# A change to a kernel

A Trainium2 kernel in raw Bass. Each change is traced through the code before it is run; then its result is given, and at the end why.

## The inputs

From the reference program:

~~~python
D_MODEL = 1024
BATCH = 1
SEQ = 256
DEPTH = 2
MIX = D_MODEL
A_WIDTH = MIX // 2
M_WIDTH = MIX - A_WIDTH
A_HEADS = 4
A_DH = A_WIDTH // (2 * A_HEADS)
A_DV = 2 * A_DH
M_HEADS = 4
M_DH = M_WIDTH // M_HEADS
CONV_K = 4
CHUNK = 64
Q_BLOCK = 128
N_BUCKETS = 32
MAX_DIST = 128
D_FF = (7 * D_MODEL) // 2
N_EXPERTS = 8
TOP_K = 2
EPS = 1e-6
IN_SIZES = (A_WIDTH, A_WIDTH, A_WIDTH, M_WIDTH, M_WIDTH, M_WIDTH, M_WIDTH, M_HEADS, M_HEADS)
IN_W = sum(IN_SIZES)
IN_SPLITS = tuple(int(s) for s in np.cumsum(IN_SIZES)[:-1])
kernel_name = "hymba_diffattn_mlstm_moe_trunk"
F32 = jnp.float32
_drawn_inputs = setup_inputs
def setup_inputs(seed: int = 0) -> dict:
    key = jax.random.key(seed)
    ks = jax.random.split(key, 24)
    n_dense = (DEPTH + 1) // 2
    n_moe = DEPTH // 2
    D = D_MODEL
    nrm = jax.random.normal
    gate_b = jnp.stack([
        0.1 * nrm(ks[8], (DEPTH, M_HEADS), F32),
        jnp.linspace(3.0, 6.0, M_HEADS, dtype=F32)[None, :] + 0.1 * nrm(ks[9], (DEPTH, M_HEADS), F32),
    ], axis=1)
    return {
        "x": nrm(ks[0], (BATCH, SEQ, D), F32),
        "c": nrm(ks[1], (BATCH, D), F32),
        "rel_bias": 0.5 * nrm(ks[2], (N_BUCKETS, A_HEADS), F32),
        "ada_w": 0.5 * D ** -0.5 * nrm(ks[3], (DEPTH, D, 6 * D), F32),
        "ada_b": 0.02 * nrm(ks[4], (DEPTH, 6 * D), F32),
        "norm_g": 1.0 + 0.05 * nrm(ks[5], (DEPTH, 4, D), F32),
        "w_in": D ** -0.5 * nrm(ks[6], (DEPTH, D, IN_W), F32),
        "gate_b": gate_b,
        "conv_w": CONV_K ** -0.5 * nrm(ks[10], (DEPTH, CONV_K, 2 * M_WIDTH), F32),
        "conv_b": 0.02 * nrm(ks[11], (DEPTH, 2 * M_WIDTH), F32),
        "lam_vec": 0.1 * nrm(ks[12], (DEPTH, 4, A_DH), F32),
        "attn_norm_g": 1.0 + 0.05 * nrm(ks[13], (DEPTH, A_DV), F32),
        "mlstm_norm_g": 1.0 + 0.05 * nrm(ks[14], (DEPTH, M_WIDTH), F32),
        "w_out": MIX ** -0.5 * nrm(ks[15], (DEPTH, MIX, D), F32),
        "ffn_w1": D ** -0.5 * nrm(ks[16], (n_dense, D, D_FF), F32),
        "ffn_w3": D ** -0.5 * nrm(ks[17], (n_dense, D, D_FF), F32),
        "ffn_w2": D_FF ** -0.5 * nrm(ks[18], (n_dense, D_FF, D), F32),
        "router_w": D ** -0.5 * nrm(ks[19], (n_moe, D, N_EXPERTS), F32),
        "moe_w1": D ** -0.5 * nrm(ks[20], (n_moe, N_EXPERTS, D, D_FF), F32),
        "moe_w3": D ** -0.5 * nrm(ks[21], (n_moe, N_EXPERTS, D, D_FF), F32),
        "moe_w2": D_FF ** -0.5 * nrm(ks[22], (n_moe, N_EXPERTS, D_FF, D), F32),
    }
def setup_inputs(seed=0):
    import zlib
    import numpy as np
    out = dict(_drawn_inputs(seed))
    spreads = {}
    factors = {'conv_b': 5.485}
    for name, (base, spread) in spreads.items():
        noise = np.random.default_rng([zlib.crc32(name.encode()), seed]).standard_normal(out[name].shape)
        drawn = base * np.exp(spread * noise) if base else spread * noise
        out[name] = jnp.asarray(drawn.astype(out[name].dtype))
    for name, factor in factors.items():
        out[name] = (out[name] * factor).astype(out[name].dtype)
    return out
~~~

## The kernel

This version passes the check below. Parts that the changes do not touch are left out, as marked.

~~~python
import math
from contextlib import ExitStack
import numpy as np
import concourse.bass as bass
from concourse import mybir
F32 = mybir.dt.float32
F32R = mybir.dt.float32r
I32 = mybir.dt.int32
U32 = mybir.dt.uint32
ACT = mybir.ActivationFunctionType
ALU = mybir.AluOpType
AX = mybir.AxisListType.X
P = 128
S = 256
NT = S // P
D = 1024
# ... lines 17 to 22 left out
NC = 512
# ... lines 24 to 31 left out
GROUPS = [("gate", 0), ("up", 0)]
for _c in range(1, NCH):
    GROUPS += [("gate", _c), ("up", _c), ("down", _c - 1)]
GROUPS += [("down", NCH - 1)]
PASS_Q = 4 * len(GROUPS)
LAST_Q = {g: 4 * i + 3 for i, g in enumerate(GROUPS)}
assert PASS_Q % MOE_RAW == 0 and PASS_Q % SPLIT == 0
def turn_after(c, blocks):
    if c == 0:
        return LAST_Q[("gate", 1)]
    return LAST_Q[("down", c - 1)] - (2 if blocks == 1 else 0)
W_IN = [("mq", 1536), ("mk", 2048), ("mv", 2560), ("mo", 3072), ("aq", 0), ("ak", 512), ("av", 1024)]
# ... lines 44 to 49 left out
ADA_ORDER = [0, 1, 2, 3, 4, 7, 8, 9, 6, 5]
ADA_EARLY = 5
LATE_ADA = [(0, 10), (0, 11)] + [(1, n) for n in range(12)]
# ... lines 53 to 58 stand in the diff
        for q in range(4):
            yield ("ada", 0, n), q
    for l in range(L):
# ... lines 62 to 69 left out
        if l == 0:
            for i in range(len(GROUPS)):
                p = ("ada", *next(late)) if i in LATE_BESIDE else None
                for q in range(4):
                    yield ("ffn", 0, i), q
                    if p is not None:
                        yield p, q
PLAN = list(plan())
RAW_AT, SPLIT_AT = {}, {}
for _p, _q in PLAN:
    RAW_AT[_p, _q] = len(RAW_AT)
    if _p[0] != "ada":
        SPLIT_AT[_p, _q] = len(SPLIT_AT)
# ... lines 83 to 106 left out
def trunk(nc, x, c, rel_bias, ada_w, ada_b, norm_g, w_in, gate_b, conv_w, conv_b, lam_vec, attn_norm_g,
          mlstm_norm_g, w_out, ffn_w1, ffn_w3, ffn_w2, router_w, moe_w1, moe_w3, moe_w2, tables, out):
    with ExitStack() as ctx:
# ... lines 110 to 112 left out
        def sem(name):
            if name not in sems:
                sems[name] = ctx.enter_context(nc.semaphore(name))
            return sems[name]
# ... lines 117 to 123 left out
        xs = sb("xs", [P, NT, D])
        xn = sb("xn", [P, NT, D])
        K = sb("K", [P, 1536])
        grow = sb("grow", [P, 3, D])
# ... lines 128 to 140 left out
        small = sb("small", [P, 64])
        att = sb("att", [P, H, 8])
        area = sb("area", [P, 13568])
        ident, negm, before, iota, ones = (K[:, i * P:(i + 1) * P] for i in range(5))
# ... lines 145 to 169 left out
        acc1 = part(0, len(LATE_ADA), NC)
        pool_w = part(11264, 2, NC)
        ytmp0 = part(6144, D)
        ytmp1 = part(8192, D)
# ... lines 174 to 179 left out
        y_sb = part(0, NT, D)
        ye_sb = part(2048, D)
# ... lines 182 to 200 left out
        PS = ctx.enter_context(nc.psum_tensor("PS", [P, 8, 512], F32))
        scratch = nc.dram_tensor("bias_rows_dram", [H, P, 384], F32)
        def source(p, q):
# ... lines 204 to 206 left out
            if kind == "in":
                at = W_IN[n][1]
# ... lines 209 to 212 left out
        def hidden_source(w1, w3, w2, n, q):
            what, ch = GROUPS[n]
# ... lines 215 to 227 left out
        class Pass:
            def __init__(self, blocks, chunks_before, e=None, round_=0):
                self.blocks, self.e, self.round = blocks, e, round_
                self.chunks_before = chunks_before
            def _v(self, base, per):
                base += per * NE * self.round
                return base if self.e is None else self.e * per + base
            def raw(self, q):
                if self.e is None:
                    return RAW_AT[("ffn", 0, q // 4), q % 4] + 1
                return self._v(RAW_MOE + q + 1, PASS_Q)
            def moe_loaded(self, q):
                return self._v(16 * (q // MOE_RAW + 1), 16 * PASS_Q // MOE_RAW)
            def split(self, q):
                if self.e is None:
                    return SPLIT_AT[("ffn", 0, q // 4), q % 4] + 1
                return self._v(SPLIT_MOE + q + 1, PASS_Q)
            def split_static(self, q):
                return (SPLIT_AT[("ffn", 0, 0), 0] if self.e is None else SPLIT_MOE) + q
            def chunk(self, ch):
# ... lines 248 to 253 stand in the diff
            def gate_bank(self, b):
                return b if self.blocks == 2 else 0
            def up_bank(self, b):
                return 2 + b if self.blocks == 2 else 1
            def turn_bank(self, b):
                return 2 + b if self.blocks == 2 else 7
        dense = Pass(NT, 0)
# ... lines 261 to 268 left out
        def _(sync):
            for r, (p, q) in enumerate(PLAN):
                if r >= RAW:
                    sync.wait_ge(sem("raw_used"), r - RAW + 1)
                wide = p[0] == "ffn" and GROUPS[p[2]][0] == "down"
                sync.dma_start(raw_slot(r, wide), source(p, q)).then_inc(sem(f"raw_loaded{r % RAW}"), 16)
            def expert_load(e, q, free):
                w1, w3, w2 = (w[0, bass.ds(e, 1)].rearrange("o a b -> (o a) b") for w in (moe_w1, moe_w3, moe_w2))
                what = GROUPS[q // 4][0]
                dst = moe_slot(q) if what == "down" else moe_slot(q).rearrange("p (k n) -> p k n", k=2)
                sync.wait_ge(sem("raw_used"), free)
                sync.dma_start(dst, hidden_source(w1, w3, w2, q // 4, q % 4)
                               ).then_inc(sem(f"moe_loaded{q % MOE_RAW}"), 16)
            def moe_round(r):
                base = RAW_MOE + r * NE * PASS_Q
                for q in range(MOE_RAW):
                    if r == 0 and q < RAW:
                        free = RAW_MOE - (RAW_MOE - 1 - q) % RAW
                    elif r == 0:
                        if q == RAW:
                            sync.wait_ge(sem("hT_lo_done"), TURNS)
# ... lines 290 to 305 left out
            for i in range(NT):
                sync.wait_ge(sem("x_final"), i + 1)
                sync.dma_start(out[0, i * P:(i + 1) * P, :], xs[:, i, :]).then_inc(sem("out_stored"), 16)
            sync.wait_ge(sem("out_stored"), 16 * NT)
        @block.gpsimd
        def _(pool):
# ... lines 312 to 317 left out
            def gate_row_loads(l, sub, g, n):
                at = (2 + 3 * sub) * D
                pool.dma_start(grow[:, g, :], ada_b[l, at:at + D].partition_broadcast(P)
                               ).then_inc(sem(f"grow_loaded{2 * l + sub}"), 16)
                pool.dma_start(ngb[:, n, :], norm_g[l, 1 + 2 * sub, :].partition_broadcast(P)
                               ).then_inc(sem(f"grow_loaded{2 * l + sub}"), 16)
# ... lines 324 to 329 left out
            def ada_sums(first, last):
                for i in range(first * KT, last * KT):
# ... lines 332 to 334 left out
                    if k == 0:
                        nc.gpsimd.tensor_scalar(acc, row, cact[:, k:k + 1], None, ALU.mult).then_inc(sem("pool_scaled"), 1)
                        pool.wait_ge(sem("pool_scaled"), i + 1)
                    else:
                        nc.gpsimd.tensor_scalar(row, row, cact[:, k:k + 1], None, ALU.mult).then_inc(sem("pool_scaled"), 1)
                        pool.wait_ge(sem("pool_scaled"), i + 1)
                        nc.gpsimd.tensor_tensor(acc, acc, row, ALU.add).then_inc(sem("pool_added"), 1)
# ... lines 342 to 357 left out
            pool.wait_ge(sem("x_added"), 2)
# ... lines 359 to 361 left out
            pool.wait_ge(sem("hT_lo_done"), 12)
# ... lines 363 to 366 left out
        def _(act):
# ... lines 368 to 377 left out
            ):
                n = src.shape[0]
                act.dma_start(tabs[at:at + n, t, :], src).then_inc(sem("rows_loaded"), 16)
            for i in range(NT):
                act.dma_start(xs[:, i, :], x[0, i * P:(i + 1) * P, :]).then_inc(sem(f"x_loaded{i}"), 16)
            done = [0]
            def after(ins):
                done[0] += 1
                ins.then_inc(sem("act_step"), 1)
                act.wait_ge(sem("act_step"), done[0])
            def hi_quarter(src, w, w_free):
                if w_free is not None:
                    act.wait_ge(sem("w_used"), w_free)
                nc.scalar.activation(w_hi[:, w % SPLIT, :], src, ACT.Copy).then_inc(sem("hi_ready"), 1)
            def plan_quarter(p, q):
                w = SPLIT_AT[p, q]
                r = RAW_AT[p, q]
                act.wait_ge(sem(f"raw_loaded{r % RAW}"), 16 * (r // RAW + 1))
                hi_quarter(raw[:, r % RAW, :], w, w - SPLIT + 1 if w >= SPLIT else None)
            def ahead(p):
                for q in range(AHEAD):
                    plan_quarter(p, q)
# ... lines 400 to 412 stand in the diff
                    act.wait_ge(sem(taken[0]), taken[1])
                for b in range(4):
                    turns[0] += 1
                    t = turns[0]
                    act.wait_ge(sem("turned"), t)
                    if t > 2:
                        act.wait_ge(sem("hT_lo_done"), t - 2)
# ... lines 420 to 425 left out
                                         ACT.Copy).then_inc(sem("hT_hi_done"), 1)
# ... lines 427 to 433 stand in the diff
            act.wait_ge(sem("bias_rows"), 1)
            nc.scalar.activation(brows, PS[:, 0:4, 0:384], ACT.Copy).then_inc(sem("bias_rows_copied"), 1)
            act.wait_ge(sem("lam_sums"), 1)
            nc.scalar.activation(lamc[:, 0:4], small[:, 8:12], ACT.Exp).then_inc(sem("lam_exp"), 1)
            def evacuate(l, n):
                name = W_IN[n][0]
                b = 2 * (n % 2)
                act.wait_ge(sem("w_used"), SPLIT_AT[("in", l, n), 3] + 1)
# ... lines 442 to 445 left out
                elif name == "ak":
# ... lines 447 to 470 left out
            def mixer(l):
# ... lines 472 to 487 left out
                for h in range(H + 2):
                    if h < H:
# ... lines 490 to 493 left out
                        for cc in range(2):
                            for i in range(NT):
                                o, w = (0, P) if i == 0 else (P, S)
                                at = 2 * cc + i
                                ins = nc.scalar.activation(
                                    pr[:, h % 2, cc, o:o + w], PS[:, score_bank(h) + cc, o:o + w], ACT.Exp,
                                    bias=att[:, h, at:at + 1], accum_out=att[:, h, 4 + at:5 + at])
# ... lines 501 to 507 left out
                    if h == H:
                        act.wait_ge(sem("head_squares"), l + 1)
                        roots[0] += 1
                        root(mroot, msq, roots[0], 1.0 / P)
                    if h >= 2:
                        g = h - 2
                        act.wait_ge(sem("head_mixed"), H * l + g + 1)
                        for i in range(NT):
                            after(nc.scalar.activation(sqh, xn[:, i, g * P:(g + 1) * P], ACT.Square,
                                                       accum_out=small[:, 16 + 4 * i + g:17 + 4 * i + g]))
                roots[0] += 1
                root(small[:, 24:32], small[:, 16:24], roots[0], 1.0 / P)
                split_turned(lambda k: mixA[:, k:k + 1], lambda k: 0.0)
# ... lines 521 to 532 stand in the diff
                for ch in range(NCH):
                    if q == LAST_Q[("gate", ch)] + SPLIT:
                        act.wait_ge(sem("w_used"), ps.split(LAST_Q[("gate", ch)]))
                        for b in range(ps.blocks):
                            ins = nc.scalar.activation(hidden[:, b, :], PS[:, ps.gate_bank(b), :], ACT.Silu)
                        ins.then_inc(sem("silu_done"), 1)
                    if q == turn_after(ch, ps.blocks) + SPLIT:
                        act.wait_ge(sem("hidden_turned"), ps.chunk(ch))
                        for b in range(ps.blocks):
# ... lines 542 to 544 left out
            ahead(("in", 0, 0))
            split_turned(lambda k: modA[:, 0, k:k + 1], lambda k: modcol[:, k:k + 1], ("ada_taken", 4))
            mixer(0)
            for q in range(PASS_Q):
# ... lines 549 to 559 stand in the diff
            nc.scalar.activation(tw[:, 2:4], tw[:, 0:2], ACT.Exp).then_inc(sem("top_exp"), 1)
            def modulate(k, n):
# ... lines 562 to 571 left out
            def moe_round(r):
# ... lines 573 to 576 left out
                with act.Fori(0, NE) as e:
                    ps = moe_pass(e, r)
                    for q in range(PASS_Q):
                        extras(ps, q)
                        if q == 4:
                            act.wait_ge(sem("w_used"), ps.split(0))
                            nc.scalar.activation(ye_sb.rearrange("p (a b) -> p a b", a=2), PS[:, 4:6, :], ACT.Copy
# ... lines 584 to 589 left out
                        if q == PASS_Q - 1:
                            act.wait_ge(sem("w_used"), ps.split(LAST_Q[("up", NCH - 1)]))
                            expert_hi(e + g0 + 2)
                        act.wait_ge(sem(f"moe_loaded{q % MOE_RAW}"), ps.moe_loaded(q))
                        hi_quarter(moe_slot(q), ps.split_static(q), ps.split(q) - SPLIT)
                act.wait_ge(sem("w_used"), SPLIT_MOE + (r + 1) * NE * PASS_Q)
                nc.scalar.activation(ye_sb.rearrange("p (a b) -> p a b", a=2), PS[:, 4:6, :], ACT.Copy
                                     ).then_inc(sem("ye_ready"), 1)
            moe_round(0)
            act.wait_ge(sem("flag_ready"), 1)
# ... lines 600 to 606 stand in the diff
            def after(ins):
                done[0] += 1
                ins.then_inc(sem("dve_step"), 1)
                dve.wait_ge(sem("dve_step"), done[0])
            def lo_quarter(src, w, hi):
                dve.wait_ge(sem("hi_ready"), hi)
                nc.vector.tensor_tensor(w_lo[:, w % SPLIT, :], src, w_hi[:, w % SPLIT, :],
                                        ALU.subtract).then_inc(sem("raw_used"), 1)
            def plan_quarter(p, q):
                lo_quarter(raw[:, RAW_AT[p, q] % RAW, :], SPLIT_AT[p, q], SPLIT_AT[p, q] + 1)
            roots = [0]
            def ahead(p):
                for q in range(AHEAD):
                    plan_quarter(p, q)
            def invert_root(dst, src):
# ... lines 622 to 632 stand in the diff
                    turns[0] += 1
                    dve.wait_ge(sem("hT_hi_done"), turns[0])
                    nc.vector.tensor_tensor(hT_lo[:, 2 * b:2 * b + 2, :], htmp[:, b % 2, :].rearrange("p (k n) -> p k n", k=2),
                                            hT_hi[:, 2 * b:2 * b + 2, :], ALU.subtract).then_inc(sem("hT_lo_done"), 1)
            def ada_acc(l, n):
                if (l, n) in LATE_ADA:
                    return acc1[:, LATE_ADA.index((l, n)), :]
                return acc0[:, n % 2, :] if n < 5 else acc56[:, n - 5, :]
            def ada_sum(l, n, q):
# ... lines 642 to 644 left out
                r = RAW_AT[("ada", l, n), q]
                dve.wait_ge(sem(f"raw_loaded{r % RAW}"), 16 * (r // RAW + 1))
                v = raw_slot(r, False)
                for j in range(2):
                    k = 2 * q + j
                    if k == 0:
                        ins = nc.vector.tensor_scalar(acc, v[:, j, :], cact[:, k:k + 1], None, ALU.mult)
                    else:
                        ins = nc.vector.scalar_tensor_tensor(acc, v[:, j, :], cact[:, k:k + 1], acc, ALU.mult, ALU.add)
                    if j == 0:
                        after(ins)
                ins.then_inc(sem("raw_used"), 1)
                dve.wait_ge(sem("raw_used"), r + 1)
            def gate_row(l, n, bank, g, gain):
                sub, half = (0 if n // 2 == 2 else 1), slice((n % 2) * NC, (n % 2 + 1) * NC)
                dve.wait_ge(sem(f"grow_loaded{2 * l + sub}"), 32)
                after(nc.vector.tensor_tensor(grow[:, g, half], PS[:, bank, :], grow[:, g, half], ALU.add))
                return nc.vector.tensor_tensor(grow[:, g, half], grow[:, g, half], ngb[:, gain, half], ALU.mult)
            def mod_columns(l, n, count, bank):
                c = slice(4 * n, 4 * (n + count))
                after(nc.vector.tensor_tensor(modcol[:, c], PS[:, bank, c],
                                              colT[:, 1, 48 * l + c.start:48 * l + c.stop], ALU.add))
            def mod_scale(l, sub):
                at, s = 8 * (4 * l + 2 * sub), 8 * (1 + 3 * sub)
                return nc.vector.scalar_tensor_tensor(modA[:, sub, :], modcol[:, s:s + 8], 1.0, colT[:, 0, at:at + 8],
                                                      ALU.add, ALU.mult)
            def ada_take(n):
                i = ADA_ORDER.index(n)
                dve.wait_ge(sem("ada_summed"), i + 1 if i < ADA_EARLY else len(ADA_ORDER))
# ... lines 674 to 682 left out
                ins.then_inc(sem("ada_taken"), 1)
            def late_row(m, l, n, bank, g, gain):
                dve.wait_ge(sem("late_rows_summed"), m)
                gate_row(l, n, bank, g, gain).then_inc(sem("late_rows_taken"), 1)
                dve.wait_ge(sem("late_rows_taken"), m)
            def conv(l, half, tap):
                if tap == 0:
                    dve.wait_ge(sem("w_used"), SPLIT_AT[("in", l, half), 3] + 1)
# ... lines 691 to 694 left out
                for j in range(4):
# ... lines 696 to 701 left out
                    else:
                        ins = nc.vector.scalar_tensor_tensor(qk[:, n, tap:S], psv[:, 0:S - tap], wt, qk[:, n, tap:S],
                                                             ALU.mult, ALU.add)
# ... lines 705 to 712 left out
            def gate_rows_in(l):
                dve.wait_ge(sem("gates_done"), l + 1)
                after(nc.vector.memset(grows[:, 7, :], 1.0))
                nc.vector.tensor_scalar(zi, PS[0:H, 7, 0:S], gbias[:, 2 * l:2 * l + 1], None, ALU.add)
                nc.vector.tensor_scalar(zf, PS[0:H, 7, S:2 * S], gbias[:, 2 * l + 1:2 * l + 2], None, ALU.add
                                        ).then_inc(sem("gate_pre"), 1)
            def gate_chain(l):
                dve.wait_ge(sem("log_done"), l + 1)
                after(nc.vector.scalar_tensor_tensor(lnf, zf, 0.0, lnf, ALU.min, ALU.subtract))
                after(nc.vector.tensor_tensor_scan(cum, grows[:, 7, :], lnf, 0.0, ALU.mult, ALU.add))
                after(nc.vector.tensor_tensor(a_row, zi, cum, ALU.subtract))
# ... lines 724 to 740 stand in the diff
                return v.unsqueeze(2).to_broadcast([P, H, P])
            def mlstm_weights(l, h):
# ... lines 743 to 745 left out
                nc.vector.scalar_tensor_tensor(Sw, PS[:, 5, 0:384], float(P) ** -0.5, E, ALU.mult, ALU.mult
                                               ).then_inc(sem("sw_done"), 1)
            def mlstm_out(l):
# ... lines 749 to 751 left out
                after(nc.vector.scalar_tensor_tensor(dn, dn, -1.0, dn, ALU.mult, ALU.max))
# ... lines 753 to 755 left out
                for i in range(NT):
                    nc.vector.tensor_tensor(heads(xn[:, i, NC:D]), heads(PS[:, 6 + i, :]), wide(dn[:, 4 * i:4 * i + 4]),
                                            ALU.mult).then_inc(sem("num_taken"), 1)
                    dve.wait_ge(sem("num_taken"), NT * l + i + 1)
            def mlstm_gate(l, i):
                v = xn[:, i, NC:D]
# ... lines 762 to 775 left out
            def combine(l, h):
# ... lines 777 to 786 left out
                for i in range(NT):
                    ins = nc.vector.scalar_tensor_tensor(xn[:, i, o], PS[:, 4 + h % 2, i * P:(i + 1) * P], r[:, i:i + 1], xn[:, i, o],
                                                         ALU.mult, ALU.subtract)
                ins.then_inc(sem("head_mixed"), 1)
            def mixer(l):
                split_gates(l, l)
                for n in range(len(W_IN)):
                    for q in range(4):
# ... lines 795 to 807 left out
                            nc.vector.tensor_copy(acol[:], PS[:, 7, 0:16].rearrange("p (a b) -> p a b", a=NT)
                                                  ).then_inc(sem("gate_cols_copied"), 1)
# ... lines 810 to 815 stand in the diff
                nc.vector.tensor_scalar(mixA[:, 0:H], colT[:, 2, l:l + 1].to_broadcast([P, H]),
                                        float(1.0 - (0.8 - 0.6 * math.exp(-0.3 * l))), None, ALU.mult)
                after(nc.vector.tensor_copy(mixA[:, H:2 * H], colT[:, 2, 2 + 4 * l:6 + 4 * l]))
                mlstm_out(l)
                for h in range(H + 2):
# ... lines 821 to 826 left out
                    if h == H:
                        invert_root(mroot, mroot)
                        for i in range(NT):
                            nc.vector.tensor_tensor(heads(xn[:, i, NC:D]), heads(xn[:, i, NC:D]),
                                                    wide(mroot[:, 4 * i:4 * i + 4]), ALU.mult)
                invert_root(small[:, 24:32], small[:, 24:32])
                for i in range(NT):
                    nc.vector.tensor_tensor(heads(xn[:, i, 0:NC]), heads(xn[:, i, 0:NC]),
                                            wide(small[:, 24 + 4 * i:28 + 4 * i]), ALU.mult).then_inc(sem("mixed_ready"), 1)
                split_turned()
                for n in range(2):
# ... lines 838 to 848 stand in the diff
                    if q == LAST_Q[("up", ch)] + SPLIT:
                        dve.wait_ge(sem("w_used"), ps.split(LAST_Q[("up", ch)]))
                        dve.wait_ge(sem("silu_done"), ps.chunk(ch))
                        for b in range(ps.blocks):
                            ins = nc.vector.tensor_tensor(hidden[:, b, :], PS[:, ps.up_bank(b), :], hidden[:, b, :], ALU.mult)
                        ins.then_inc(sem("hidden_ready"), 1)
                    if q == turn_after(ch, ps.blocks) + SPLIT:
                        dve.wait_ge(sem("sT_hi_done"), ps.chunk(ch))
                        for b in range(ps.blocks):
# ... lines 858 to 867 left out
            def lambda_sums():
                dve.wait_ge(sem("lam_loaded"), 16)
                lv = lamrow.rearrange("p (a b) d -> p a b d", b=2)
                after(nc.vector.tensor_tensor(lamp, lv[:, :, 0, :], lv[:, :, 1, :], ALU.mult))
                nc.vector.tensor_reduce(small[:, 8:12], lamp, AX, ALU.add).then_inc(sem("lam_sums"), 1)
            nc.vector.memset(eps[:], EPS).then_inc(sem("eps_ready"), 1)
            dve.wait_ge(sem("cact_ready"), 1)
            for n in range(4):
                for q in range(4):
                    ada_sum(0, n, q)
# ... lines 878 to 884 stand in the diff
            ada_take(3)
            ahead(("in", 0, 0))
            split_turned()
            dve.wait_ge(sem("lam_exp"), 1)
            for l in range(L):
                lam_init = 0.8 - 0.6 * math.exp(-0.3 * l)
                after(nc.vector.scalar_tensor_tensor(lamc[:, 4 + l:5 + l], lamc[:, 2 * l:2 * l + 1], float(lam_init),
                                                     lamc[:, 2 * l + 1:2 * l + 2], ALU.add, ALU.subtract))
# ... lines 893 to 895 left out
            for g in range(len(GROUPS)):
                for q in range(4):
                    extras(dense, 4 * g + q)
                    if g or q >= AHEAD:
# ... lines 900 to 920 stand in the diff
            nc.vector.tensor_copy(lgT, PS[0:NE, 6, 0:S]).then_inc(sem("logit_rows"), 1)
# ... lines 922 to 933 left out
            nc.vector.tensor_tensor(sel[:, :, 0:NE], pick[:, 0], pick[:, 1], ALU.add).then_inc(sem("sel_ready"), 1)
            dve.wait_ge(sem("ranks_done"), 1)
            after(nc.vector.tensor_copy(ranks[:, :, 0:NE], PS[:, 6, 16:32].rearrange("p (a b) -> p a b", a=NT)))
            def router_rest():
                dve.wait_ge(sem("top_exp"), 1)
                after(nc.vector.tensor_scalar(tw[:, 4:6], tw[:, 2:4], 1.0, None, ALU.add))
# ... lines 940 to 967 left out
            def moe_round(r):
                g0 = (NE + 1) * r
                if r:
                    nc.vector.tensor_scalar(ranks, ranks, -float(P), None, ALU.add).then_inc(sem("ranks_moved"), 1)
# ... lines 972 to 977 left out
                with dve.Fori(0, NE) as e:
                    ps = moe_pass(e, r)
                    for q in range(PASS_Q):
# ... lines 981 to 987 left out
                        if q == PASS_Q - 1:
                            expert_lo(e + g0 + 2)
                        lo_quarter(moe_slot(q), ps.split_static(q), ps.split(q))
# ... lines 991 to 993 left out
            over = dve.value_load(flag[0:1, 0:1], min_val=0, max_val=1)
# ... lines 995 to 1001 stand in the diff
                nc.tensor.matmul(dst, a_hi, b_hi, start=start, stop=False, skip_group_check=True)
# ... lines 1003 to 1009 left out
            turned = [0]
# ... lines 1011 to 1030 stand in the diff
                if n in POOL_ADA:
                    m = POOL_ADA.index(n)
                    pe.wait_ge(sem("pool_added"), (KT - 1) * (m + 1))
                    acc = accp[m]
                else:
                    pe.wait_ge(sem("raw_used"), RAW_AT[("ada", 0, n), 3] + 1)
                    acc = acc0[:, n % 2, :] if n < 5 else acc56[:, n - 5, :]
                if n:
                    pe.wait_ge(sem("ada_taken"), min(ADA_ORDER.index(n), ADA_EARLY))
                if n // 2 == 2:
                    mm(PS[:, 5 if n == 4 else 1, :], ones, acc).then_inc(sem("ada_summed"), 1)
                else:
                    columns(acc, n, 0 if n >= 6 else 4).then_inc(sem("ada_summed"), 1)
            def columns(acc, n, bank):
                for j in range(4):
                    ins = mm(PS[:, bank, 4 * n + j:4 * n + j + 1], acc[:, j * P:(j + 1) * P], ones[:, 0:1])
                return ins
            def late_rows(first, rows):
                for m, (l, n, bank) in enumerate(rows):
                    mm(PS[:, bank, :], ones, acc1[:, LATE_ADA.index((l, n)), :]).then_inc(sem("late_rows_summed"), 1)
            def small_rows(l, dsts):
                pe.wait_ge(sem("gw_split"), l + 1)
                n = 8 // len(dsts)
                for i, dst in enumerate(dsts):
                    c = slice(i * n, (i + 1) * n)
                    for k in range(KT):
# ... lines 1057 to 1065 stand in the diff
                                    hi[:, j, :], lo[:, j, :], k == 0, k == KT - 1)
                return ins
# ... lines 1068 to 1084 left out
            def mlstm_logits(l, h):
# ... lines 1086 to 1088 left out
                else:
                    pe.wait_ge(sem("qk_ready"), 2 * (l + 1))
                    if l == 0:
                        pe.wait_ge(sem("ada_taken"), ADA_EARLY)
                    else:
                        pe.wait_ge(sem("late_rows_taken"), 6)
# ... lines 1095 to 1149 left out
            def mixer(l):
                for n, (name, _) in enumerate(W_IN):
                    piece_free(l, n)
                    b = 2 * (n % 2)
                    for q in range(4):
# ... lines 1155 to 1159 left out
                        w = SPLIT_AT[("in", l, n), q]
                        pe.wait_ge(sem("raw_used"), RAW_AT[("in", l, n), q] + 1)
                        if n == 0:
                            split_ready(q)
                        if name in FEATURE_MAJOR:
                            ins = feature_quarter(w, q, b)
                        else:
                            ins = token_quarter(w, q, (b, b + 1))
                        ins.then_inc(sem("w_used"), 1)
                    if n == 0:
# ... lines 1170 to 1175 stand in the diff
                            mm(PS[:, 7, 8 * i:8 * i + 4], grows[:, 4, i * P:(i + 1) * P], ident[0:H, 0:H])
                            ins = mm(PS[:, 7, 8 * i + 4:8 * i + 8], grows[:, 6, i * P:(i + 1) * P], ident[0:H, 0:H])
# ... lines 1178 to 1181 left out
                for h in range(H):
                    turn_probs(l, h)
                    if h + 2 < H:
# ... lines 1185 to 1202 stand in the diff
                pe.wait_ge(sem("raw_used"), ps.raw(q))
                if ps.e is None and q < 4:
                    split_ready(q)
                if qq == 0 and what == "gate" and ch == 1:
# ... lines 1207 to 1216 stand in the diff
                                        w_hi[:, w % SPLIT, n * NC:(n + 1) * NC], w_lo[:, w % SPLIT, n * NC:(n + 1) * NC],
                                        ch == 0 and qq == 0, ch == NCH - 1 and qq == 3)
                else:
                    hi, lo = split_view(w)
                    for b in range(ps.blocks):
                        bank = ps.gate_bank(b) if what == "gate" else ps.up_bank(b)
                        for j in range(2):
# ... lines 1224 to 1230 stand in the diff
                        for b in range(ps.blocks):
                            for f in range(4):
                                ins = nc.tensor.transpose(PS[:, ps.turn_bank(b), f * P:(f + 1) * P],
                                                          hidden[:, b, f * P:(f + 1) * P], ident)
                        ins.then_inc(sem("hidden_turned"), 1)
# ... lines 1236 to 1245 left out
            turn("xn_ready", (1, 2))
            pe.wait_ge(sem("cols_ready"), 1)
# ... lines 1248 to 1266 stand in the diff
            for i in range(NT):
                ins = nc.tensor.transpose(PS[:, 7, 8 * i:8 * i + 8], lgT[:, i * P:(i + 1) * P], ident[0:NE, 0:NE])
# ... lines 1269 to 1275 left out
            def gather():
                for k in range(KT):
                    for i in range(NT):
                        ins = mm(PS[:, 2 + k // 4, (k % 4) * P:(k % 4 + 1) * P], xn[:, i, k * P:(k + 1) * P], disp[:, i, :],
                                 k % 4 == 0 and i == 0, i == NT - 1)
                ins.then_inc(sem("gathered"), 1)
            def scatter():
                for i in range(NT):
                    for n in range(2):
                        ins = mm(PS[:, (6 if i == 0 else 2) + n, :], combT[:, i * P:(i + 1) * P], ye_sb[:, n * NC:(n + 1) * NC])
# ... lines 1286 to 1320 left out
            pe.wait_ge(sem("y_complete"), 1)
# ... lines 1322 to 1336 left out
~~~

## The check

Each version is built for the chip and then run in the instruction-level simulator with its race detector on. The run must end, and the outputs must be finite and agree with the reference within bounds. A version can fail by a data race, a semaphore race, a deadlock, NaN or inf, wrong values, a read of memory that it has not written, or a refusal by the build. The simulator fills memory that was never written with NaN and refuses most reads of bytes that still belong to an earlier tile. The race detector takes semaphore waits and drains, with what follows from them, as order. Queue order serves between TensorE's matmuls and transposes, except in the row-tile case below; on another engine it does not order a compute instruction's write after an earlier compute instruction's read, whatever the distance. It also counts as data races, when nothing orders them, two engines on one PSUM bank and 32-partition quadrant, reads included; two matmuls from different row tiles of one tiling mode into one bank and quadrant; and two Pool instructions in which different Q7 cores both read or both write the same 16 partitions, the cores being counted from each operand's start partition. A wait on an engine's compute instruction covers its earlier compute instructions. Most reads of SBUF or PSUM bytes last written under another tensor's name are refused, padding included.

## Change 1, to the kernel above

~~~diff
--- before.py
+++ after.py
@@ -53,6 +53,7 @@
 LATE_POOL = LATE_ADA[8:]
 LATE_BESIDE = (1, 3, 6, 8, 11, 13, 15, 17)
 TURNS = 4 * 6
+LATE_ROWS_1 = [(4, 4, 0, 1, 3), (5, 5, 0, 1, 4), (10, 6, 2, 3, 5), (11, 6, 2, 3, 16)]
 def plan():
     late = iter(LATE_ADA)
     for n in range(4):
@@ -248,6 +249,8 @@
                 return self._v(self.chunks_before + ch + 1, NCH)
             def expert(self, n=1):
                 return self._v(n, 1)
+            def blocks_of(self, tile):
+                return range(self.blocks) if tile is None else [tile]
             def turned_cols(self, ch, b):
                 at = (b if self.blocks == 2 else ch % 2) * P
                 return slice(at, at + P)
@@ -400,13 +403,24 @@
             def root(dst, src, n, scale):
                 nc.scalar.activation(dst, src, ACT.Sqrt, bias=eps[:, 0:1], scale=scale).then_inc(sem("root_done"), 1)
             roots = [0]
-            def norm_tokens(src, junk, what, n):
+            def norm_token(src, junk, i):
+                after(nc.scalar.activation(junk, src, ACT.Square, accum_out=small[:, i:i + 1]))
+                roots[0] += 1
+                root(small[:, 2 + i:3 + i], small[:, i:i + 1], roots[0], 1.0 / D)
+            def between_layers(k, last, following):
                 for i in range(NT):
-                    if what is not None:
-                        act.wait_ge(sem(what[i]), n[i])
-                    after(nc.scalar.activation(junk(i), src(i), ACT.Square, accum_out=small[:, i:i + 1]))
-                    roots[0] += 1
-                    root(small[:, 2 + i:3 + i], small[:, i:i + 1], roots[0], 1.0 / D)
+                    if i == 0:
+                        act.wait_ge(sem("y_first"), k + 1)
+                    else:
+                        act.wait_ge(sem("w_used"), last)
+                    junk = xn[:, i, :]
+                    norm_token(PS[:, 4 + 2 * i:6 + 2 * i, :], junk.rearrange("p (a b) -> p a b", a=2), i)
+                    if following is not None:
+                        plan_quarter(following, 2 * i)
+                    act.wait_ge(sem("x_added"), NT * k + i + 1)
+                    norm_token(xs[:, i, :], junk, i)
+                    if following is not None and i == 0:
+                        plan_quarter(following, 1)
             turns = [0]
             def split_turned(scale, bias, taken=None):
                 if taken is not None:
@@ -427,7 +441,9 @@
             act.wait_ge(sem("c_loaded"), 16)
             nc.scalar.activation(cact[:], cT[:], ACT.Silu).then_inc(sem("cact_ready"), 1)
             act.wait_ge(sem("eps_ready"), 1)
-            norm_tokens(lambda i: xs[:, i, :], lambda i: xn[:, i, :], ("x_loaded0", "x_loaded1"), (16, 16))
+            for i in range(NT):
+                act.wait_ge(sem(f"x_loaded{i}"), 16)
+                norm_token(xs[:, i, :], xn[:, i, :], i)
             act.wait_ge(sem("cols_turned"), 1)
             after(nc.scalar.activation(colT[:].rearrange("p a b -> p (a b)")[:, 0:240], PS[:, 4, 0:240], ACT.Copy))
             nc.scalar.activation(colT[:, 2, 0:10], PS[:, 4, 2 * P:2 * P + 10], ACT.Copy).then_inc(sem("cols_ready"), 1)
@@ -521,12 +537,7 @@
                 for n in range(2):
                     for q in range(0 if n else AHEAD, 4):
                         plan_quarter(("out", l, n), q)
-                if l == 0:
-                    ahead(("ffn", 0, 0))
-                act.wait_ge(sem("w_used"), SPLIT_AT[("out", l, 1), 3] + 1)
-                norm_tokens(lambda i: PS[:, 4 + 2 * i:6 + 2 * i, :], lambda i: xn[:, i, :].rearrange("p (a b) -> p a b", a=2),
-                            None, None)
-                norm_tokens(lambda i: xs[:, i, :], lambda i: xn[:, i, :], ("x_added",) * 2, (4 * l + 1, 4 * l + 2))
+                between_layers(2 * l, SPLIT_AT[("out", l, 1), 3] + 1, ("ffn", 0, 0) if l == 0 else None)
                 split_turned(lambda k: modA[:, 1, k:k + 1], lambda k: modcol[:, 24 + k:25 + k],
                              ("late_cols_taken", 1) if l else ("ada_taken", 10))
             def extras(ps, q):
@@ -549,11 +560,7 @@
                 extras(dense, q)
                 if q >= AHEAD:
                     plan_quarter(("ffn", 0, q // 4), q % 4)
-            ahead(("in", 1, 0))
-            act.wait_ge(sem("w_used"), dense.split(PASS_Q - 1))
-            norm_tokens(lambda i: PS[:, 4 + 2 * i:6 + 2 * i, :], lambda i: xn[:, i, :].rearrange("p (a b) -> p a b", a=2),
-                        None, None)
-            norm_tokens(lambda i: xs[:, i, :], lambda i: xn[:, i, :], ("x_added",) * 2, (3, 4))
+            between_layers(1, dense.split(PASS_Q - 1), ("in", 1, 0))
             split_turned(lambda k: modA[:, 0, k:k + 1], lambda k: modcol[:, k:k + 1], ("late_cols_taken", 1))
             mixer(1)
             act.wait_ge(sem("top_gap"), 1)
@@ -600,7 +607,9 @@
             over = act.value_load(flag[0:1, 0:1], min_val=0, max_val=1)
             with act.If(over > 0):
                 moe_round(1)
-            norm_tokens(lambda i: y_sb[:, i, :], lambda i: ye_sb, ("y_complete",) * 2, (1, 1))
+            for i in range(NT):
+                act.wait_ge(sem("y_complete"), 1)
+                norm_token(y_sb[:, i, :], ye_sb, i)
         @block.vector
         def _(dve):
             done = [0]
@@ -622,11 +631,10 @@
                 roots[0] += 1
                 dve.wait_ge(sem("root_done"), roots[0])
                 after(nc.vector.reciprocal(dst, src))
-            def normalise():
-                for i in range(NT):
-                    invert_root(small[:, 4 + i:5 + i], small[:, 2 + i:3 + i])
-                    nc.vector.tensor_scalar(xn[:, i, :], xs[:, i, :], small[:, 4 + i:5 + i], None,
-                                            ALU.mult).then_inc(sem("xn_ready"), 1)
+            def normalise(i):
+                invert_root(small[:, 4 + i:5 + i], small[:, 2 + i:3 + i])
+                nc.vector.tensor_scalar(xn[:, i, :], xs[:, i, :], small[:, 4 + i:5 + i], None,
+                                        ALU.mult).then_inc(sem("xn_ready"), 1)
             turns = [0]
             def split_turned():
                 for b in range(4):
@@ -724,17 +732,24 @@
                 after(nc.vector.tensor_tensor_scan(run_max, a_row, a_row, 0.0, ALU.max, ALU.max))
                 after(nc.vector.tensor_scalar(zi, run_max, -1.0, None, ALU.mult))
                 nc.vector.tensor_tensor(stab, cum, run_max, ALU.add).then_inc(sem("gate_ready"), 1)
-            def post(l, sub, y, n):
-                ytmp = ytmp0 if n == 0 else ytmp1
+            def post(l, sub, y, k, i):
+                ytmp = ytmp0 if k == 0 else ytmp1
+                invert_root(small[:, 4 + i:5 + i], small[:, 2 + i:3 + i])
+                after(nc.vector.scalar_tensor_tensor(ytmp.rearrange("p (a b) -> p a b", a=2), y, small[:, 4 + i:5 + i],
+                                                     grow[:, (sub, 2 * sub)[l], :].rearrange("p (a b) -> p a b", a=2),
+                                                     ALU.mult, ALU.mult))
+                nc.vector.tensor_tensor(xs[:, i, :], xs[:, i, :], ytmp, ALU.add).then_inc(
+                    sem("x_final" if k == 3 else "x_added"), 1)
+                if k < 3:
+                    dve.wait_ge(sem("x_added"), NT * k + i + 1)
+            def between_layers(l, sub, k, following):
                 for i in range(NT):
-                    invert_root(small[:, 4 + i:5 + i], small[:, 2 + i:3 + i])
-                    after(nc.vector.scalar_tensor_tensor(ytmp.rearrange("p (a b) -> p a b", a=2), y(i), small[:, 4 + i:5 + i],
-                                                         grow[:, (sub, 2 * sub)[l], :].rearrange("p (a b) -> p a b", a=2),
-                                                         ALU.mult, ALU.mult))
-                    nc.vector.tensor_tensor(xs[:, i, :], xs[:, i, :], ytmp, ALU.add).then_inc(
-                        sem("x_final" if n == 3 else "x_added"), 1)
-                    if n < 3:
-                        dve.wait_ge(sem("x_added"), NT * n + i + 1)
+                    post(l, sub, PS[:, 4 + 2 * i:6 + 2 * i, :], k, i)
+                    if following is not None:
+                        plan_quarter(following, 2 * i)
+                    normalise(i)
+                    if following is not None and i == 0:
+                        plan_quarter(following, 1)
             def heads(v):
                 return v.rearrange("p (h d) -> p h d", h=H)
             def wide(v):
@@ -810,6 +825,10 @@
                         for h in range(H):
                             if 4 * (n - 4) + q == DECAY_AT[h] + 3:
                                 mlstm_weights(l, h)
+                        if l == 1:
+                            for m, (piece, bank, g, gain, at) in enumerate(LATE_ROWS_1):
+                                if 4 * n + q == at:
+                                    late_row(3 + m, 1, piece, bank, g, gain)
                         if n or q >= AHEAD:
                             plan_quarter(("in", l, n), q)
                 ahead(("out", l, 0))
@@ -838,11 +857,9 @@
                     for q in range(0 if n else AHEAD, 4):
                         plan_quarter(("out", l, n), q)
                 if l == 0:
-                    ahead(("ffn", 0, 0))
                     for m in ADA_ORDER[ADA_EARLY:]:
                         ada_take(m)
-                post(l, 0, lambda i: PS[:, 4 + 2 * i:6 + 2 * i, :], 2 * l)
-                normalise()
+                between_layers(l, 0, 2 * l, ("ffn", 0, 0) if l == 0 else None)
                 split_turned()
             def extras(ps, q):
                 for ch in range(NCH):
@@ -878,7 +895,8 @@
                 if n == 0:
                     relative_bias()
                     lambda_sums()
-                    normalise()
+                    for i in range(NT):
+                        normalise(i)
                     dve.wait_ge(sem("cols_ready"), 1)
                 else:
                     ada_take(n - 1)
@@ -900,21 +918,15 @@
                         plan_quarter(("ffn", 0, g), q)
                     if g in LATE_BESIDE:
                         ada_sum(*LATE_ADA[LATE_BESIDE.index(g)], q)
-            ahead(("in", 1, 0))
-            late_row(1, 0, 10, 1, 1, 0)
-            late_row(2, 0, 11, 2, 1, 0)
+            late_row(1, 0, 10, 0, 1, 0)
+            late_row(2, 0, 11, 1, 1, 0)
             dve.wait_ge(sem("late_cols_summed"), 1)
-            mod_columns(1, 0, 4, 0)
-            mod_columns(1, 6, 4, 0)
+            mod_columns(1, 0, 4, 2)
+            mod_columns(1, 6, 4, 2)
             mod_scale(1, 0)
             mod_scale(1, 1).then_inc(sem("late_cols_taken"), 1)
-            late_row(3, 1, 4, 3, 0, 1)
-            post(0, 1, lambda i: PS[:, 4 + 2 * i:6 + 2 * i, :], 1)
-            normalise()
+            between_layers(0, 1, 1, ("in", 1, 0))
             split_turned()
-            late_row(4, 1, 5, 4, 0, 1)
-            late_row(5, 1, 10, 5, 2, 3)
-            late_row(6, 1, 11, 7, 2, 3)
             mixer(1)
             split_gates(2, None)
             dve.wait_ge(sem("gates_done"), 3)
@@ -995,7 +1007,8 @@
             with dve.If(over > 0):
                 moe_round(1)
             nc.vector.memset(small[:, 58:59], 0.0).then_inc(sem("y_complete"), 1)
-            post(1, 1, lambda i: y_sb[:, i, :].rearrange("p (a b) -> p a b", a=2), 3)
+            for i in range(NT):
+                post(1, 1, y_sb[:, i, :].rearrange("p (a b) -> p a b", a=2), 3, i)
         @block.tensor
         def _(pe):
             def three(dst, a_hi, a_lo, b_hi, b_lo, start, stop):
@@ -1011,20 +1024,20 @@
             def turn(src_sem, counts):
                 for i in range(NT):
                     pe.wait_ge(sem(src_sem), counts[i])
-                if turned[0]:
-                    pe.wait_ge(sem("hT_lo_done"), turned[0])
-                if turned[0] == 8:
-                    pe.wait_ge(sem("ada_taken"), 10)
-                if turned[0] == 12:
-                    pe.wait_ge(sem("late_rows_taken"), 3)
-                for b in range(4):
-                    for j in range(2):
-                        for i in range(NT):
+                    if i == 0 and turned[0]:
+                        pe.wait_ge(sem("hT_lo_done"), turned[0])
+                    if i == 0 and turned[0] == 8:
+                        pe.wait_ge(sem("ada_taken"), len(ADA_ORDER))
+                    if i == 0 and turned[0] == 12:
+                        pe.wait_ge(sem("late_cols_taken"), 1)
+                    for b in range(4):
+                        for j in range(2):
                             k = 2 * b + j
                             ins = nc.tensor.transpose(PS[:, b, j * S + i * P:j * S + (i + 1) * P],
                                                       xn[:, i, k * P:(k + 1) * P], ident)
-                    ins.then_inc(sem("turned"), 1)
-                    turned[0] += 1
+                        if i == NT - 1:
+                            ins.then_inc(sem("turned"), 1)
+                turned[0] += 4
             def split_ready(q=3):
                 pe.wait_ge(sem("hT_lo_done"), turned[0] - 3 + max(q, 1))
             def ada_reduce(n):
@@ -1057,9 +1070,9 @@
                         split_ready(k // 2)
                         ins = three(dst, gw_hi[:, k, c], gw_lo[:, k, c], hT_hi[:, k, :], hT_lo[:, k, :], k == 0, k == KT - 1)
                 ins.then_inc(sem("gates_done"), 1)
-            def token_quarter(w, q, banks):
+            def token_quarter(w, q, banks, tiles=range(NT)):
                 hi, lo = split_view(w)
-                for i in range(NT):
+                for i in tiles:
                     for j in range(2):
                         k = 2 * q + j
                         ins = three(PS[:, banks[i], :], hT_hi[:, k, i * P:(i + 1) * P], hT_lo[:, k, i * P:(i + 1) * P],
@@ -1170,6 +1183,9 @@
                         small_rows(l, [PS[0:H, 7, 0:S], PS[0:H, 7, S:2 * S]])
                     if l == 0 and n == 2:
                         ada_reduce(4)
+                    if l == 1 and n == 2:
+                        pe.wait_ge(sem("late_rows_taken"), 5)
+                        late_rows(5, [(1, LATE_ROWS_1[3][0], LATE_ROWS_1[3][1])])
                     if n == 3:
                         pe.wait_ge(sem("gate_ready"), l + 1)
                         for i in range(NT):
@@ -1185,18 +1201,24 @@
                         scores(l, h + 2)
                     attn_sums(l, h)
                 turn("mixed_ready", (NT * l + 1, NT * l + 2))
-                for n in range(2):
+                for q in range(4):
+                    w = SPLIT_AT[("out", l, 0), q]
+                    pe.wait_ge(sem("raw_used"), RAW_AT[("out", l, 0), q] + 1)
+                    split_ready(q)
+                    token_quarter(w, q, (4, 6)).then_inc(sem("w_used"), 1)
+                if l == 0:
+                    for m in ADA_ORDER[ADA_EARLY:]:
+                        ada_reduce(m)
+                for i in range(NT):
                     for q in range(4):
-                        w = SPLIT_AT[("out", l, n), q]
-                        pe.wait_ge(sem("raw_used"), RAW_AT[("out", l, n), q] + 1)
-                        if n == 0:
-                            split_ready(q)
-                        token_quarter(w, q, (4 + n, 6 + n)).then_inc(sem("w_used"), 1)
-                    if l == 0 and n == 0:
-                        for m in ADA_ORDER[ADA_EARLY:]:
-                            ada_reduce(m)
+                        pe.wait_ge(sem("raw_used"), RAW_AT[("out", l, 1), q] + 1)
+                        ins = token_quarter(SPLIT_AT[("out", l, 1), q], q, (5, 7), [i])
+                        if i == NT - 1:
+                            ins.then_inc(sem("w_used"), 1)
+                        elif q == 3:
+                            ins.then_inc(sem("y_first"), 1)
                 turn("xn_ready", (4 * l + 3, 4 * l + 4))
-            def hidden_quarter(ps, q):
+            def hidden_quarter(ps, q, tile=None):
                 what, ch = GROUPS[q // 4]
                 qq = q % 4
                 w = ps.split_static(q)
@@ -1207,10 +1229,10 @@
                     pe.wait_ge(sem("silu_done"), ps.chunk(0))
                 if qq == 0 and what == "up" and ch > 0 and ps.blocks == 2:
                     pe.wait_ge(sem("sT_lo_done"), ps.chunk(ch - 1))
-                if qq == 0 and what == "down":
+                if qq == 0 and what == "down" and tile != 1:
                     pe.wait_ge(sem("sT_lo_done"), ps.chunk(ch))
                 if what == "down":
-                    for b in range(ps.blocks):
+                    for b in ps.blocks_of(tile):
                         c = ps.turned_cols(ch, b)
                         for n in range(2):
                             ins = three(PS[:, 4 + 2 * b + n, :], sT_hi[:, qq, c], sT_lo[:, qq, c],
@@ -1224,7 +1246,10 @@
                             k = 2 * qq + j
                             ins = three(PS[:, bank, :], hT_hi[:, k, b * P:(b + 1) * P], hT_lo[:, k, b * P:(b + 1) * P],
                                         hi[:, j, :], lo[:, j, :], k == 0, k == KT - 1)
-                ins.then_inc(sem("w_used"), 1)
+                if tile != 0:
+                    ins.then_inc(sem("w_used"), 1)
+                elif qq == 3:
+                    ins.then_inc(sem("y_first"), 1)
                 for c2 in range(NCH):
                     if q == turn_after(c2, ps.blocks):
                         pe.wait_ge(sem("hidden_ready"), ps.chunk(c2))
@@ -1248,19 +1273,19 @@
             for n in range(4):
                 ada_reduce(n)
             mixer(0)
-            for q in range(PASS_Q):
+            for q in range(PASS_Q - 4):
                 hidden_quarter(dense, q)
-            pe.wait_ge(sem("raw_used"), RAW_AT[("in", 1, 0), 0])
+            late_rows(0, ((0, 10, 0), (0, 11, 1)))
             pe.wait_ge(sem("sT_lo_done"), NCH)
-            late_rows(0, ((0, 10, 1), (0, 11, 2)))
             pe.wait_ge(sem("pool_added"), (KT - 1) * (len(POOL_ADA) + len(LATE_POOL)))
             for n in (0, 1, 2, 3, 6, 7, 8, 9):
-                ins = columns(acc1[:, LATE_ADA.index((1, n)), :], n, 0)
+                ins = columns(acc1[:, LATE_ADA.index((1, n)), :], n, 2)
             ins.then_inc(sem("late_cols_summed"), 1)
-            late_rows(2, ((1, 4, 3),))
-            pe.wait_ge(sem("x_added"), 4)
-            late_rows(3, ((1, 5, 4), (1, 10, 5), (1, 11, 7)))
+            for i in range(NT):
+                for q in range(PASS_Q - 4, PASS_Q):
+                    hidden_quarter(dense, q, i)
             turn("xn_ready", (5, 6))
+            late_rows(2, [(1, piece, bank) for piece, bank, *_ in LATE_ROWS_1[:3]])
             mixer(1)
             small_rows(2, [PS[0:NE, 6, 0:S]])
             pe.wait_ge(sem("logit_rows"), 1)
~~~

### Trace

1. The diff, in order.
   - `LATE_ROWS_1` gives (piece, bank, grow row, gain, position): banks 4, 5, 6, 6 at positions 3, 4, 5, 16.
   - `blocks_of` selects tiles of a down quarter.
   - ACT: `norm_token` and `between_layers` replace `norm_tokens` and `ahead`, with the new semaphore `y_first`.
   - DVE: `normalise(i)`, `post(..., k, i)`, `between_layers`; late rows 3 to 6 move into `mixer(1)`; rows 1, 2 use banks 0, 1 and columns use bank 2.
   - PE: `turn` goes tile by tile; the last `out` piece and the last dense down group run tile 0, then tile 1; the late reductions move.

2. Counts of `y_first`. PE increments at the last quarter of tile 0 in mixer 0, in the dense pass (`elif qq == 3`) and in mixer 1: values 1, 2, 3. ACT waits `k + 1` for k = 0, 1, 2. MoE quarters have `tile=None`, so `tile != 0` raises `w_used` as before. One engine increments, and the counts agree.

3. Could keeping four weight quarters deadlock? Tile 0 of `("out", l, 1)` reads quarters 0..3 and raises no `w_used`. Quarter 3 must be split before slot 0 is released, which needs SPLIT >= 4. SPLIT is in left-out lines. The MoE code places its wait for `ps.split(0)` at `q == 4`, and `hi_quarter` there waits for `ps.split(q) - SPLIT`; the two coincide at SPLIT = 4. Also, NCH = 7 gives 21 groups and PASS_Q = 84; the last `turn_after` is 79, and `79 + SPLIT` must be at most 83 to be executed. These fit 4. Quarters 80..83 then need only slots of 76..79, all used before tile 0.

4. Are the following quarters in order? Both ACT and DVE split 0, then 1 in the first trip and 2 in the second. Later loops start at `AHEAD`, whose value is left out; three quarters fit this form. ACT quarter 0 waits for the first `w_used` of tile 1, and PE needs nothing from DVE for tile 1. No cycle follows.

5. Root order. ACT makes y0, x0, y1, x1. DVE consumes post 0, normalise 0, post 1, normalise 1. At k = 1, x0 waits for `x_added` 3 and x1 for 4; DVE produces exactly these. ACT's x0 square rewrites `small[:,0]` after `x_added`, which follows DVE's wait on the y0 root, so that root's read is finished. `small[:,2]` has been inverted by then too. DVE's second `ytmp` write follows its wait on `x_added`.

6. PSUM during overlap. Tile 0 is in banks 4 and 5, tile 1 in 6 and 7. ACT reads 4 and 5 while PE writes 6 and 7; DVE reads 4 and 5 after ACT's root. The Trainium skill's PSUM page makes a collision a matter of bank and quadrant, and these banks differ. Tile 1's y read waits for full `w_used`.

7. Tile-wise `turn`. Tile 0 transposes write banks 0..3 after the first `xn_ready`, with `hT_lo_done` already waited for. `turned` rises by 1 per bank only after tile 1, four in all. For the mixed turn, `mixed_ready` NT*l+1 follows DVE's wait on ACT's last root, so the score reads and the mLSTM half of tile 0 are complete. At 8 the wait is `ada_taken` 10; at 12 it is `late_cols_taken`, which DVE raises after rows 1, 2 and all the columns in banks 0..2. Each prior reader is closed.

8. Moved dense reductions. PE has waited for the raw count of quarter 79 (group 19), later than the last `LATE_BESIDE` group, 17, so `acc1` rows 0 and 1 are complete. Is the silu read of banks 0 and 1 finished? Quarter 79 also waits for `hidden_ready` of chunk 6, which follows silu. Bank 2 is used after `sT_lo_done` 7. ACT and DVE do that turn in extras at q = 83, after splitting 82; that split needs only quarter 78 used. It does not deadlock.

9. Late rows in mixer 1. PE issues sums 3, 4, 5 into banks 4, 5, 6 after both `xn_ready` values, so y has been read. DVE takes them at positions 3, 4, 5 before splitting each. After piece 2, PE waits for taken 5 and rewrites bank 6 as sum 6. DVE takes it at 16, before splitting 16. `mlstm_logits` waits for taken 6; DVE's weights start at position 19 or later. Projection banks are 0..3 and gates use 7. The grow rows are 0, 0, 2, 2 and gains 1, 1, 3, 3, unchanged. The counts close.

10. Does shared `area` memory break under the longer lifetimes? Row (1, 11) is `acc1` index 13, floats 6656..7168, now read after piece 2. Some of the conv output is written before it; its offsets are left out. Layer 0 likewise reads `acc0` after piece 2, though that names another location.

11. The second overlay: at k = 1 DVE writes `ytmp1`, floats 8192..9216, after `y_first`, while tile 1 still reads `sT_hi` and `sT_lo`. Formerly all of `w_used` stood in front. The offsets of `sT_hi` and `sT_lo` are left out, so no overlap is shown. `acc1` ends at 7168 and `pool_w` starts at 11264, leaving 4096 floats: room for `ytmp1` and three buffers of 1024, but no proof of their places.

12. Other lifetimes. `xn` junk writes at tile 0 follow `y_first`, a later PE instruction than the transposes that read `xn`. `hT_hi` is rewritten only after `turned`, later than the tile 1 matmuls. The late-ADA accumulators in layer 0 are read by PE before tile 0. The new operands are the old forms.

13. Weighing. Every printed semaphore count and bank closes. The riskiest new access is `ytmp1` written during tile 1, whose closing line would be the unprinted `sT` layout; next is `acc1` row 13. If either overlaps, a data race would come first. The riskiest printed access, the late row sums over banks 0 and 1, is closed by `hidden_ready` of chunk 6. The forecast is a pass, with a data race as the main alternative.

Verdict before the run: it passes the check (chance of passing: 68 in 100).

### Result

The version passed the check.

## Why change 1 passed

A near version deadlocked:

~~~text
DeadlockException: Deadlock detected!
simulate(): machine quiescent with 11 timeline(s) still parked — deadlock:
  The program has branches, so an instruction said to be still to come may never run.
  Core 0: ACT is stuck at I-4381 (Activation, kernel.py:407): y_complete (Sem204) is 1 and must be >= 2. Everything found on this core that adds to it has run; DVE I-6613 (Memset, kernel.py:1009) is the last in program order.
  Core 0: DVE is stuck at I-6622 (Reciprocal, kernel.py:633): root_done (Sem165) is 19 and must be >= 20. ACT I-4383 (Activation, kernel.py:404) would add 1, but comes 1 instruction after I-4381, where ACT is stuck.
[cut]
~~~

From that version to this one:

~~~diff
--- before.py
+++ after.py
@@ -609,5 +609,5 @@
                 moe_round(1)
             for i in range(NT):
-                act.wait_ge(sem("y_complete"), i + 1)
+                act.wait_ge(sem("y_complete"), 1)
                 norm_token(y_sb[:, i, :], ye_sb, i)
         @block.vector
~~~

The near version broke at the split of one helper call into per-tile waits at the end. `y_complete` is raised by one instruction, `nc.vector.memset(small[:, 58:59], 0.0).then_inc(sem("y_complete"), 1)`, so its final value is 1 for both tiles. The passing ACT loop waits `act.wait_ge(sem("y_complete"), 1)` on each trip, as the removed `(1, 1)` did.

The near version waited for `i + 1`. Its message shows `y_complete` at 1 with 2 required and no adder left. ACT never issued tile 1's Square or root. DVE's second final `post` calls `invert_root` and needs `root_done` 20. The roots are 2 at the start, 4 in the two mixers, 12 in three `between_layers`, and 2 at the end: 20, with 19 reached.

`y_first` behaves differently: three raises, for k = 0, 1 and 2, match ACT's `k + 1`. The early read is also kept apart by bank: tile 0's y is in 4 and 5, while TensorE writes 6 and 7 in the dense pass and only 7 in the mixers. The skill's PSUM page makes collision a matter of bank and quadrant. The rule for the deadlock comes from the code's counts and the message.

The trace in hindsight. The forecast was right. Steps 2, 5 and 6 carried it. Step 13 overreaches with "Every printed semaphore count and bank closes": `y_complete` was never counted, neither there nor in an earlier step. Its one raise gives 1, and both waits ask for 1. Step 5 orders the roots inside `between_layers` but does not total them; the total is 20. Step 6 is loose in saying that PE writes 6 and 7 during the overlap: in the mixers the tile 1 trip of `("out", l, 1)` writes only bank 7, bank 6 having been filled by the first piece. Its conclusion holds. 

Steps 3 and 4 inferred SPLIT and AHEAD from left-out lines. Steps 10 and 11 left area offsets open. The pass settles for the checker that `ytmp1` against `sT_hi` and `sT_lo`, and `acc1` row 13 until its late read, raise no reported race; it settles nothing about the chip.

To carry over. When a helper that took a tuple of wait counts is unrolled into a loop over tiles, compare each trip's wait value with the number of increments its producer really makes, at every call site including the final one.
